# A change to a kernel

A Trainium2 kernel in Tile. Each change is traced through the code before it is run; then its result is given, and at the end why.

## The inputs

From the reference program:

~~~python
D_MODEL = 1024
BATCH = 1
SEQ = 256
DEPTH = 1
CHUNK = 64
N_HEADS_A = 4
HEAD_DIM_A = 64
WIDTH_A = N_HEADS_A * 2 * HEAD_DIM_A
Q_BLOCK = 128
N_HEADS_B = 8
HEAD_DIM_B = 64
WIDTH_B = N_HEADS_B * HEAD_DIM_B
N_PREV_CHUNKS = 8
REL_CLIP = 128
IN_COLS = 3 * WIDTH_A + 3 * WIDTH_B + 2 * D_MODEL
N_EXPERTS = 32
TOP_K = 4
D_FF = 1024
SWIGLU_ALPHA = 1.702
SWIGLU_LIMIT = 7.0
EXPERT_BLOCK = 128
DEEPNORM_ALPHA = (2 * DEPTH) ** 0.25
DEEPNORM_BETA = (8 * DEPTH) ** -0.25
LN_EPS = 1e-5
kernel_name = "hybrid_diffattn_chunkband_moe_deepnorm"
_drawn_inputs = setup_inputs
def setup_inputs(seed: int = 0) -> dict:
    key = jax.random.key(seed)
    ks = jax.random.split(key, 24)
    L, D, E, F = DEPTH, D_MODEL, N_EXPERTS, D_FF
    nrm = lambda k, shape: jax.random.normal(k, shape, jnp.float32)
    col_scale = np.ones((IN_COLS,), np.float32)
    col_scale[2 * WIDTH_A:3 * WIDTH_A] = DEEPNORM_BETA
    col_scale[3 * WIDTH_A + 2 * WIDTH_B:3 * WIDTH_A + 3 * WIDTH_B] = DEEPNORM_BETA
    return {
        "x": nrm(ks[0], (BATCH, SEQ, D)),
        "ln_in_g": 1.0 + 0.05 * nrm(ks[1], (D,)),
        "ln_in_b": 0.02 * nrm(ks[2], (D,)),
        "w_in": nrm(ks[3], (L, D, IN_COLS)) * (D ** -0.5) * jnp.asarray(col_scale),
        "b_gate": 0.02 * nrm(ks[4], (L, 2 * D)),
        "lambda_q1": 0.1 * nrm(ks[5], (L, HEAD_DIM_A)),
        "lambda_k1": 0.1 * nrm(ks[6], (L, HEAD_DIM_A)),
        "lambda_q2": 0.1 * nrm(ks[7], (L, HEAD_DIM_A)),
        "lambda_k2": 0.1 * nrm(ks[8], (L, HEAD_DIM_A)),
        "subln_w": 1.0 + 0.05 * nrm(ks[9], (L, 2 * HEAD_DIM_A)),
        "rel_bias": 0.1 * nrm(ks[10], (L, N_HEADS_B, 2 * REL_CLIP + 1)),
        "w_branch_a": nrm(ks[11], (L, WIDTH_A, D)) * (WIDTH_A ** -0.5) * DEEPNORM_BETA,
        "w_branch_b": nrm(ks[12], (L, WIDTH_B, D)) * (WIDTH_B ** -0.5) * DEEPNORM_BETA,
        "w_out": nrm(ks[13], (L, D, D)) * (D ** -0.5) * DEEPNORM_BETA,
        "ln1_g": 1.0 + 0.05 * nrm(ks[14], (L, D)),
        "ln1_b": 0.02 * nrm(ks[15], (L, D)),
        "w_router": nrm(ks[16], (L, D, E)) * (D ** -0.5),
        "b_router": 0.01 * nrm(ks[17], (L, E)),
        "w_exp_in": nrm(ks[18], (L, E, D, 2 * F)) * (D ** -0.5) * DEEPNORM_BETA,
        "b_exp_in": 0.01 * nrm(ks[19], (L, E, 2 * F)),
        "w_exp_out": nrm(ks[20], (L, E, F, D)) * (F ** -0.5) * DEEPNORM_BETA,
        "b_exp_out": 0.01 * nrm(ks[21], (L, E, D)),
        "ln2_g": 1.0 + 0.05 * nrm(ks[22], (L, D)),
        "ln2_b": 0.02 * nrm(ks[23], (L, D)),
    }
def setup_inputs(seed=0):
    import zlib
    import numpy as np
    out = dict(_drawn_inputs(seed))
    spreads = {}
    factors = {'b_gate': 8.0,
     'lambda_q1': 200.0,
     'lambda_k1': 4.376,
     'lambda_q2': 5.276,
     'lambda_k2': 7.898,
     'subln_w': 5.985,
     'rel_bias': 8.0,
     'w_branch_b': 3.266,
     'b_router': 21.388,
     'b_exp_in': 26.34,
     'b_exp_out': 8.0,
     'ln2_b': 2.913}
    for name, (base, spread) in spreads.items():
        noise = np.random.default_rng([zlib.crc32(name.encode()), seed]).standard_normal(out[name].shape)
        drawn = base * np.exp(spread * noise) if base else spread * noise
        out[name] = __import__('jax').numpy.asarray(drawn.astype(out[name].dtype))
    for name, factor in factors.items():
        out[name] = (out[name] * factor).astype(out[name].dtype)
    return out
~~~

## The kernel

This version passes the check below. Parts that the changes do not touch are left out, as marked.

~~~python
import math
from contextlib import ExitStack
import concourse.bass as bass
import concourse.tile as tile
from concourse import mybir
from concourse.masks import make_identity
from concourse._compat import with_exitstack
F32 = mybir.dt.float32
F32R = mybir.dt.float32r
BF16 = mybir.dt.bfloat16
I32 = mybir.dt.int32
AF = mybir.ActivationFunctionType
# ... lines 13 to 15 left out
PSUM = bass.MemoryType.PSUM
DRAM = bass.MemoryType.DRAM
P = 128
D = 1024
S = 256
NT = S // P
KC = D // P
HA = 4
HB = 8
DH = 64
NE = 32
FF = 1024
CAP = 64
HALF_CAP = 32
# ... lines 30 to 33 left out
ALPHA = 2.0 ** 0.25
# ... lines 35 to 46 left out
):
    nc = tc.nc
    V, A, G, T = nc.vector, nc.scalar, nc.gpsimd, nc.tensor
    const = ctx.enter_context(tc.tile_pool(name="const", bufs=1))
# ... lines 51 to 53 left out
    keep = ctx.enter_context(tc.tile_pool(name="keep", bufs=1))
    late = es_late.enter_context(tc.tile_pool(name="late", bufs=1, side="right"))
    heads = es_heads.enter_context(tc.tile_pool(name="heads", bufs=1, side="right"))
    early = es_early.enter_context(tc.tile_pool(name="early", bufs=1, side="right"))
    ps = ctx.enter_context(tc.tile_pool(name="ps", bufs=1, space=PSUM))
    n_bank = dict.fromkeys(("sc", "po", "mm", "tr"), 0)
    def bank(shape, name, tag):
        n_bank[tag] += 1
        return ps.tile(shape, F32, name=name, tag=f"{tag}{n_bank[tag] % 2}")
# ... lines 63 to 65 left out
    def turn_by_turn(shape, name):
        n_turn[0] += 1
        return keep.tile(shape, F32, name=name, tag=f"f{n_turn[0] % 4}")
# ... lines 69 to 83 left out
    def rsqrt_eps(pool, var, shape, name):
        ve = pool.tile(shape, F32, name=f"{name}_ve", tag="rs_ve", bufs=2)
        V.tensor_scalar(ve, var, LN_EPS, None, op0=ALU.add)
        r = pool.tile(shape, F32, name=f"{name}_r", tag="rs_r", bufs=2)
        pows.append(G.tensor_tensor(r, ve, nhalf[:, :shape[1]], op=ALU.pow))
        return r
    def ln_stats(halves, name, done=0):
        st = const.tile([P, 2, 6], F32, name=f"{name}_st", tag="ln_st", bufs=2)
        for j in range(2):
            V.bn_stats(st[:, j, :], halves[j])
        mv = const.tile([P, 2], F32, name=f"{name}_mv", tag="ln_mv", bufs=2)
        V.bn_aggr(mv, st)
        return mv[:, 0:1], rsqrt_eps(const, mv[:, 1:2], [P, 1], name)
    def ln_apply(halves, mu, r, g, b, dst):
        for j in range(2):
            c = slice(j * 512, (j + 1) * 512)
            V.scalar_tensor_tensor(dst[:, c], halves[j], mu, g[j], op0=ALU.subtract, op1=ALU.mult)
        for j in range(2):
            c = slice(j * 512, (j + 1) * 512)
            last = V.scalar_tensor_tensor(dst[:, c], dst[:, c], r, b[j], op0=ALU.mult, op1=ALU.add)
# ... lines 104 to 106 left out
    def split(hi, lo, src):
        A.copy(hi, src)
        return V.tensor_tensor(lo, src, hi, op=ALU.subtract)
# ... lines 110 to 112 left out
    F_TAGS = (keep, ("f0", 1), ("f1", 1))
    def split_w(src, name, tags=W_TAGS, eng=V):
# ... lines 115 to 117 left out
        for k in range(0, n, step):
            part = src[:, k:k + step, :]
            hi, lo = [tags[0].tile(list(part.shape), F32R, name=f"{name}_{k}_{i}", tag=t, bufs=bufs)
                      for i, (t, bufs) in enumerate(tags[1:])]
            A.copy(hi, part)
            (eng[k // step % len(eng)] if isinstance(eng, tuple) else eng).tensor_tensor(lo, part, hi, op=ALU.subtract)
            got += [(hi[:, i, :], lo[:, i, :]) for i in range(step)]
        return got
    def mm3(dst, a, b, first, last):
        T.matmul(dst, a[0], b[0], start=first, stop=False)
        T.matmul(dst, a[0], b[1], start=False, stop=False)
# ... lines 129 to 135 stand in the diff
        pw = ps.tile([P, P], F32, name="warm", tag=tag)
        for _ in range(n):
            T.matmul(pw, ident, ident, start=True, stop=True)
    head = ExitStack()
    head.enter_context(tc.manual_schedule(engines={ET.PE, ET.DVE, ET.Activation, ET.Pool, ET.SP}))
    xt = [turn_by_turn([P, D], f"x{t}") for t in range(NT)]
    gb_in = early.tile([4, 512], F32, name="gb_in", tag="obs")
    nc.sync.dma_start(xt[0], x[0, 0:P, :])
    nc.sync.dma_start(gb_in[0:2, :], ln_in_g.rearrange("(j c) -> j c", j=2))
    nc.sync.dma_start(gb_in[2:4, :], ln_in_b.rearrange("(j c) -> j c", j=2))
# ... lines 146 to 167 stand in the diff
    V.memset(nhalf, -0.5)
    V.memset(ones_row, 1.0)
    A.activation(ones_row, ones_row, AF.Exp, scale=0.0)
    stay_warm(8)
    sel = late.tile([4, 4, P], F32R, name="sel", tag="hT_lo")
    V.tensor_copy(sel, ident[0:4, 0:4, None].to_broadcast([4, 4, P]))
    gbs = [late.tile([4, 512], F32R, name=f"gbs{i}", tag=f"mg{i}") for i in range(2)]
    split(*gbs, gb_in)
    gb = [[bank([P, 512], f"gb_in{i}{j}", ("sc", "po")[i]) for j in range(2)] for i in range(2)]
# ... lines 177 to 180 left out
    stay_warm(8)
    hT = (const.tile([P, KC, S], F32R, name="hT_hi", tag="h1"), late.tile([P, KC, S], F32R, name="hT_lo", tag="hT_lo"))
    stats = [ln_stats(two(xt[0]), "ln0_0")]
    def centre(t, j):
        c = slice(j * 512, (j + 1) * 512)
        V.scalar_tensor_tensor(hr[t][j], xt[t][:, c], stats[t][0], gb[0][j], op0=ALU.subtract, op1=ALU.mult)
    def finish(t, j):
        V.scalar_tensor_tensor(hr[t][j], hr[t][j], stats[t][1], gb[1][j], op0=ALU.mult, op1=ALU.add)
    def turn(t, kk):
        pt = bank([P, 4, P], f"ht{t}_{kk}", "tr")
        for j in range(4):
            T.transpose(pt[:, j, :], hr[t][kk][:, j * P:(j + 1) * P], ident)
        hi, lo_ = [h[:, kk * 4:kk * 4 + 4, t * P:(t + 1) * P] for h in hT]
        A.copy(hi, pt)
        return lambda: V.tensor_tensor(lo_, pt, hi, op=ALU.subtract)
    pm_va = [bank([P, 512], f"pR2_{t}", "mm") for t in range(NT)]
    ws = {}
    def rows_part(t, k2):
        for a, b in ((0, 0), (1, 0), (0, 1)):
            for k in range(k2, k2 + 2):
                T.matmul(pm_va[t], hT[a][:, k, t * P:(t + 1) * P], ws[k2][k % 2][b],
                         start=(k == 0 and a == 0 and b == 0), stop=(k == KC - 1 and b == 1))
# ... lines 203 to 228 left out
    qa = early.tile([P, HA, S], F32, name="qa")
    ka = early.tile([P, HA, S], F32, name="ka")
    def first_split(u):
        w, c = ((w_qa, 0), (w_ka, 1))[u // 4]
        return split_w(w[:, :, u % 4 * P:(u % 4 + 1) * P], f"w{c}_{u % 4}", (A_TAGS, B_TAGS, W_TAGS, W_TAGS)[u % 4])
    def first_mm(u, ws):
        if u % 2 == 0:
            pm_first.append(bank([P, 2, S], f"pT{u // 4}_{u}", "mm"))
        for k in range(KC):
            mm3(pm_first[-1][:, u % 2, :], ws[k], [h[:, k, :] for h in hT], k == 0, k == KC - 1)
# ... lines 239 to 245 left out
    for t in range(NT):
        evac(t, va[:, t, :], pm_va[t])
    for u in range(4):
        fs.append(first_split(u + 2))
        first_mm(u, fs[u])
    bg = const.tile([P, 16], F32, name="bg")
# ... lines 252 to 257 stand in the diff
    V.tensor_copy(ext[:, 0:256], rb[:, 255::-1])
    V.tensor_copy(ext[:, 256:384], rb[:, 0:1].to_broadcast([HB, 128]))
    V.tensor_scalar(sub08, subw, 1.0 - LAM_INIT, None, op0=ALU.mult)
    lp = early.tile([1, 2, DH], F32, name="lp")
    V.tensor_tensor(lp, lamv[:, 0::2, :], lamv[:, 1::2, :], op=ALU.mult)
    ls = early.tile([1, 2], F32, name="ls")
    V.tensor_reduce(ls, lp, axis=AX.X, op=ALU.add)
    le = early.tile([1, 2], F32, name="le")
    A.activation(le, ls, AF.Exp)
    l1 = early.tile([1, 1], F32, name="l1")
    V.tensor_tensor(l1, le[:, 0:1], le[:, 1:2], op=ALU.subtract)
# ... lines 269 to 281 stand in the diff
        pt = bank([1, 2, NE], "rows_ps", "tr")
        for i in range(2):
            for k in range(KC):
                T.matmul(pt[:, i, :], g1p[:, i * KC + k:i * KC + k + 1], wr[:, k, :],
                         start=(k == 0), stop=(k == KC - 1))
        V.tensor_scalar(row[:, 0, :], pt[:, 0, :], -1.0, None, op0=ALU.mult)
        V.tensor_tensor(row[:, 1, :], pt[:, 1, :], br, op=ALU.add)
    def small_3():
        pt = bank([P, 2, NE], "rows_all", "tr")
        T.matmul(pt, ones_row, row, start=True, stop=True)
# ... lines 292 to 294 left out
    ones_f = early.tile([P, P], F32, name="ones_f", tag="osq")
# ... lines 296 to 302 left out
    V.scalar_tensor_tensor(ndist, dist, -1.0, dist, op0=ALU.mult, op1=ALU.min)
    bias_a = early.tile([P, HA, S], F32, name="bias_a")
    for h in range(HA):
        V.tensor_scalar(bias_a[:, h, :], ndist, 2.0 ** (-8.0 * (h + 1) / HA), None, op0=ALU.mult)
    V.memset(bias_a[0:64, :, 192:256], NEG)
    ext_d = dram.tile([HB, 384], F32, name="ext_d")
    bias_b = early.tile([P, HB, S], F32, name="bias_b")
# ... lines 310 to 344 left out
    def take(u):
# ... lines 346 to 353 left out
        else:
            for j in range(2):
                n = (c - 6) * 4 + i - 1 + j
                A.activation(gates(c - 6)[:, i - 1 + j, :], pm_of[c][:, j, :], AF.Identity if c == 9 else AF.Sigmoid,
                             bias=bg[:, n:n + 1])
# ... lines 359 to 373 left out
    class Probabilities:
# ... lines 375 to 379 left out
        def multiply(self, qT, kT, j0, hb, kind):
            t, n = self.t, self.n
            pm = [bank([P, hb, n], f"{self.name}_s{t}_{j0}_{c}", kind) for c in range(2)]
# ... lines 383 to 387 left out
        def less_max(self, j0, hb):
            t, n, pm = self.t, self.n, self.pm.pop(j0)
            if self.pr is None:
                if t == 0:
                    both = turn_by_turn([P, 2, 4, n], f"{self.name}_p{t}")
# ... lines 393 to 406 left out
        def sums(self):
            self.rs = early.tile([P, 2, 4], F32, name=f"{self.name}_rs{self.t}", tag="rsum", bufs=2)
# ... lines 409 to 436 left out
    def values_a(t):
        po = bank([P, HA, P], f"oa{t}", "po")
# ... lines 439 to 456 left out
        pt = bank([P, HA, P], f"oaT_ps{t}", "tr")
# ... lines 458 to 460 left out
        V.tensor_scalar(full, pt, sub08, None, op0=ALU.mult)
# ... lines 462 to 479 left out
    def values_b(t):
        po = bank([P, 4, P], f"ob{t}", "po")
# ... lines 482 to 504 left out
        11: [lambda: pb[1].multiply(qb(), kb(), 0, 2, "po"), lambda: pb[0].exps(0, 4)],
        12: [lambda: finish_a(1), lambda: pb[1].less_max(0, 2), lambda: divide_b(0)],
        13: [lambda: pb[1].multiply(qb(), kb(), 2, 2, "sc"), lambda: pb[1].exps(0, 2)],
# ... lines 508 to 516 left out
    for _ in range(5):
# ... lines 518 to 545 left out
    mid = ctx.enter_context(tc.tile_pool(name="mid", bufs=1))
    ring_b = ctx.enter_context(tc.tile_pool(name="ring_b", bufs=2))
    wo = [load_rows(w_out[0], i * 512, f"wo{i}", ring_a) for i in range(2)]
    g1_b = [mid.tile([P, 512], F32, name=f"g1_{n}", tag=f"t{4 + n}") for n in range(2)]
    b1_b = [mid.tile([P, 512], F32, name=f"b1_{n}", tag=f"t{6 + n}") for n in range(2)]
# ... lines 551 to 554 left out
    mgT = ([late.tile([P, 4, S], F32R, name=f"mgT_hi{i}", tag=f"mg{i}") for i in range(2)],
           [mgT_lo[:, i * 4:i * 4 + 4, :] for i in range(2)])
    for i in range(0, KC, 2):
        for b, (w, oT) in enumerate(((wba, oaT), (wbb, obT))):
            ws = split_w(w[:, :, i * P:(i + 2) * P], f"wb{b}_{i}")
            pm = bank([P, 2, S], f"br{i}_{b}", "mm")
# ... lines 561 to 567 left out
        V.tensor_tensor(full, full, g, op=ALU.add)
# ... lines 569 to 571 left out
    r1 = [keep.tile([P, D], F32, name=f"r1_{t}", tag=f"f{2 + t}") for t in range(NT)]
    pm = [[bank([P, 512], f"mo{t}_{n}", ("po", "sc")[n]) for t in range(NT)] for n in range(2)]
    def w_out_part(n, t, kk, ws):
        first, last = ((0, KC - 1), (4 + 2 * t, 3))[n]
        for k in range(kk, kk + len(ws)):
            mm3(pm[n][t], [m[k // 4][:, k % 4, t * P:(t + 1) * P] for m in mgT], ws[k - kk], k == first, k == last)
    def residual(n, t):
        c = slice(n * 512, (n + 1) * 512)
        V.scalar_tensor_tensor(r1[t][:, c], hr[t][n], ALPHA, pm[n][t], op0=ALU.mult, op1=ALU.add)
    slots = const.tile([P, 2, CAP], F32, name="slots")
    G.iota(slots, pattern=[[0, 2], [1, CAP]], base=1, channel_multiplier=0, allow_small_or_imprecise_dtypes=True)
    sel_be = const.tile([3 * NE, NE], BF16, name="sel_be")
    for i in range(3):
        V.tensor_copy(sel_be[i * NE:(i + 1) * NE, :], ident[i * NE:(i + 1) * NE, i * NE:(i + 1) * NE])
    alpha_id = const.tile([P, P], F32, name="alpha_id", tag="alpha_id")
    V.tensor_scalar(alpha_id, ident, ALPHA, None, op0=ALU.mult)
# ... lines 588 to 592 left out
    key_add = mid.tile([NE, NE], F32, name="key_add")
# ... lines 594 to 596 left out
    own_index = mid.tile([NE, 1], F32, name="own_index")
    G.iota(own_index, pattern=[[0, 1]], base=0, channel_multiplier=1, allow_small_or_imprecise_dtypes=True)
    place = mid.tile([NE, NE], F32, name="place")
# ... lines 600 to 603 left out
    by_place = mid.tile([NE, NE], F32, name="by_place")
    counts = mid.tile([NE, 1], F32, name="counts")
    sel_pl = mid.tile([3 * NE, NE], BF16, name="sel_pl")
    meta = mid.tile([1, NE + 1], I32, name="meta")
    room = mid.tile([1, NE + 1], F32, name="room")
    G.iota(room[:, 0:NE].rearrange("p (a b) -> p a b", b=2), pattern=[[0, NE // 2], [CAP - HALF_CAP, 2]], base=HALF_CAP,
           channel_multiplier=0, allow_small_or_imprecise_dtypes=True)
    G.memset(room[:, 0:1], float(CAP))
    G.memset(room[:, SECOND:SECOND + 1], float(CAP + HALF_CAP))
    G.memset(room[:, NE - 1:NE], float(HALF_CAP))
    cnt_pl = mid.tile([1, NE], I32, name="cnt_pl")
    top = const.tile([P, NT, 8], F32, name="top")
    first = const.tile([P, NT, 8], F32, name="first")
    V.memset(first, 3e38)
# ... lines 618 to 634 stand in the diff
    def choose(t):
        V.max(top[:, t, :], lg[:, t, :])
        V.tensor_copy(first[:, t, 0:4], top[:, t, 0:4])
        rep = const.tile([P, NE], F32, name=f"rep{t}", tag="rep", bufs=2)
        V.match_replace(rep, first[:, t, :], lg[:, t, :], 3e38)
        V.tensor_scalar(mask[:, t, :], rep, 3e38, None, op0=ALU.is_equal)
        V.tensor_scalar(mask_f[:, t, :], rep, 3e38, None, op0=ALU.is_equal)
    def ranks(t):
# ... lines 643 to 645 left out
        V.scalar_tensor_tensor(rank[:, t, :], pr[:, t, :], 1.0, mask_f[:, t, :], op0=ALU.add, op1=ALU.mult)
    def gate_exp(t):
        nmax = const.tile([P, 1], F32, name=f"nmax{t}", tag="nmax", bufs=2)
        V.tensor_scalar(nmax, top[:, t, 0:1], -1.0, None, op0=ALU.mult)
        ex = const.tile([P, NE], F32, name=f"ex{t}", tag="ex", bufs=2)
        A.activation(ex, lg[:, t, :], AF.Exp, bias=nmax)
        return ex
    def gate_values(t, ex):
        V.tensor_tensor(ex, ex, mask_f[:, t, :], op=ALU.mult)
        sm = const.tile([P, 1], F32, name=f"gs{t}", tag="gs", bufs=2)
        V.tensor_reduce(sm, ex, axis=AX.X, op=ALU.add)
        rs = const.tile([P, 1], F32, name=f"gr{t}", tag="gr", bufs=2)
        V.reciprocal(rs, sm)
# ... lines 659 to 689 stand in the diff
    ws1 = {4: split_w(wo_src(1, 4), "wo1_4", F_TAGS)}
    for kk in range(0, KC, 2):
        for k in range(2):
            for t in range(NT):
                w_out_part(0, t, kk + k, ws[kk][k:k + 1])
        if kk < 4:
            ws[kk + 4] = split_w(wo_src(0, kk + 4), f"wo0_{kk + 4}")
        else:
            ws1[kk - 4] = split_w(wo_src(1, kk - 4), f"wo1_{kk - 4}")
        if kk == 0:
            parts = const.tile([P, 2, 2, 512], F32R, name="wo1_6", tag="h1")
            split(parts[:, 0], parts[:, 1], wo_src(1, 6))
# ... lines 702 to 768 stand in the diff
    n_piece = [0]
    def piece(name):
        n_piece[0] += 1
        return wslot(order[(n_piece[0] - 1) % len(order)], name)
    be = keep.tile([3 * NE, 2 * FF], BF16, name="be", tag="f0")
    G.dma_start(be, be_d.rearrange("i (e a) c -> (i e) (a c)", e=NE))
    def width(pos):
        return CAP if pos < N_FIXED or (pos % 2 and pos < NE - 1) else HALF_CAP
    def room_of(pos):
        return width(pos) + (HALF_CAP if pos == SECOND else 0)
    def nth(pos):
        if pos == NE - 1:
            return NE - N_FIXED
        return (pos - 1) // 2 if width(pos) == CAP else 14 + pos // 2
# ... lines 783 to 787 left out
    def of_expert(w, e):
        return w[0, e] if isinstance(e, int) else w[0, bass.ds(e, 1)].rearrange("o r c -> (o r) c")
    def load_in(pos, e, tiles=None):
        w1 = []
        src = of_expert(w_exp_in, e).rearrange("(i p k) f -> i p k f", p=P, k=2)
        for i in range(4):
            w = (tiles[i] if tiles else piece(f"w1_{pos}_{i}")).rearrange("p (k f) -> p k f", k=2)
            nc.sync.dma_start(w, src[i])
            w1.append(w)
        return w1
    def load_out(pos, e, tiles=None):
        w2 = []
        src = of_expert(w_exp_out, e).rearrange("(i q p k) c -> i p q k c", q=2, p=P, k=2)
        for i in range(2):
            w = (tiles[i] if tiles else piece(f"w2_{pos}_{i}")).rearrange("p (q k c) -> p q k c", q=2, k=2)
# ... lines 803 to 811 left out
    def last_norm():
        rest = const.tile([3 * NE, P], F32, name="gb2_rest", tag="alpha_id")
        part = const.tile([3 * NE, P], BF16, name="gb2_part", tag="wrg")
# ... lines 815 to 826 left out
    def arrange(step):
        if step == 0:
            own = mid.tile([NE, 1], F32, name="key")
            V.tensor_tensor(keys[:, 1, :], keys[:, 0, :], ident[0:NE, 0:NE], op=ALU.mult)
            V.tensor_reduce(own, keys[:, 1, :], axis=AX.X, op=ALU.add)
            V.tensor_scalar(keys[:, 1, :], keys[:, 0, :], own, None, op0=ALU.is_gt)
            V.tensor_reduce(own, keys[:, 1, :], axis=AX.X, op=ALU.add)
            V.tensor_scalar(by_place, place, own, None, op0=ALU.is_equal)
        if step == 1:
            po = ps.tile([3 * NE, 3, NE], F32, name="order_ps", tag="tr1")
            T.matmul(po[0:1, 0, :], own_index, by_place, start=True, stop=True)
            V.tensor_copy(meta[:, 0:NE], po[0:1, 0, :])
            for i in range(3):
                T.matmul(po[i * NE:(i + 1) * NE, 1, :], ident[0:NE, 0:NE], by_place, start=True, stop=True)
            V.tensor_copy(sel_pl, po[:, 1, :])
            T.matmul(po[0:1, 2, :], counts, by_place, start=True, stop=True)
            V.tensor_copy(cnt_pl, po[0:1, 2, :])
            V.tensor_tensor(keys[0:1, 2, :], po[0:1, 2, :], room[:, 0:NE], op=ALU.is_gt)
            V.tensor_reduce(room[:, NE:], keys[0:1, 2, :], axis=AX.X, op=ALU.add)
            V.tensor_copy(meta[:, NE:], room[:, NE:])
        if step == 2:
            pt = ps.tile([NE, 2, NT, P], F32, name="tables", tag="tr0")
            for i, table in enumerate((rank, gate)):
                for t in range(NT):
                    T.transpose(pt[:, i, t, :], table[:, t, :], ident)
            A.copy(rankT, pt[:, 0])
            A.copy(gateT, pt[:, 1])
        if step == 3:
            pt = ps.tile([P, 2, NT, NE], F32, name="tables_pl", tag="tr1")
            for i, table in enumerate((rankT, gateT)):
                for t in range(NT):
                    T.matmul(pt[:, i, t, :], table[:, t, :], by_place, start=True, stop=True)
            V.tensor_copy(rank[:, :, N_FIXED:], pt[:, 0, :, N_FIXED:])
            V.tensor_copy(gate[:, :, N_FIXED:], pt[:, 1, :, N_FIXED:])
# ... lines 861 to 872 left out
    def onehots(pos, base, w, rk, tag="t6"):
        oh = mid.tile([P, NT, w], F32, name=f"oh{pos}_{base}", tag=tag)
# ... lines 875 to 882 left out
    def gather_rows(pos, base, w, oh):
        n = D * w // P
        px = ps.tile([P, n], F32, name=f"px{pos}_{base}", tag="tr0")
# ... lines 886 to 890 left out
    def gathered(pos, base, px):
        xr = keep.tile(list(px.shape), F32, name=f"xr{pos}_{base}", tag="t0")
        A.copy(xr, px)
        return xr
    def scatter_matrix(pos, base, og, st):
        pst = ps.tile([P, NT, P], F32, name=f"pst{pos}_{base}", tag="tr0")
        for t in range(NT):
            T.transpose(pst[:, t, :], og[:, t], ident)
        V.tensor_copy(st, pst)
    def gather_T(pos, base, w, xr, xe=None):
        n = P // w
        m = KC // n
        pt = ps.tile([P, m, P], F32, name=f"pxt{pos}_{base}", tag="tr0")
        xv = xr.rearrange("r (i p j) -> r i j p", p=P, j=2)
        for q in range(m):
            T.transpose(pt[:, q, :], xv[:, q // 2, q % 2, :], ident)
        if xe is None:
            xe = keep.tile([P, KC, w], F32, name=f"xe{pos}_{base}", tag="t1")
        A.copy(xe.rearrange("p (n m) s -> p n m s", n=n), pt.rearrange("p m (n s) -> p n m s", n=n))
        return xe
    def spread(i):
        pb = ps.tile([P, 512], F32, name=f"gb2_{i}", tag="tr0")
# ... lines 913 to 915 left out
        A.copy((g2, b2)[i // 2][i % 2], pb)
    def gemm1(pos, base, w, xe, w1, before=None):
        n = P // w
        c = FF // n
        if w == CAP:
            gu = [ps.tile([P, c], F32, name=f"gu{pos}_{base}_{i}", tag=f"mm{i}") for i in range(2)]
        else:
            both = ps.tile([P, 2, c], F32, name=f"gu{pos}_{base}", tag=f"mm{0 if base else pos % 2}")
            gu = [both[:, i, :] for i in range(2)]
        def add(lhsT, rows, first, last):
            if w == CAP:
                for i in range(2):
                    for q in range(n):
                        T.matmul(gu[i][q * w:(q + 1) * w, :], lhsT, rows[:, i, q * c:(q + 1) * c], start=first, stop=last)
            else:
                for q in range(n):
                    T.matmul(both[q * w:(q + 1) * w], lhsT, rows[:, :, q * c:(q + 1) * c], start=first, stop=last)
        def biases(first):
            sel = sel_be if pos < N_FIXED else sel_pl
            add(sel[:, pos:pos + 1].to_broadcast([3 * NE, w]), be.rearrange("p (i f) -> p i f", i=2), first, not first)
        late_biases = pos == 0 and base == 0
        if not late_biases:
            biases(True)
# ... lines 939 to 945 stand in the diff
        return gu
    def act(pos, base, gu, both=None, sg=None):
        c = gu[0].shape[-1]
        if both is None:
            both = keep.tile([P, 2, c], F32, name=f"a{pos}_{base}", tag="f1")
            sg = keep.tile([P, c], F32, name=f"sg{pos}_{base}", tag="t2")
        g, u = both[:, 0, :], both[:, 1, :]
        V.tensor_scalar(g, gu[0], SW_LIMIT, None, op0=ALU.min)
        A.activation(sg, g, AF.Sigmoid, scale=SW_ALPHA)
        V.tensor_scalar(u, gu[1], SW_LIMIT, -SW_LIMIT, op0=ALU.min, op1=ALU.max)
        V.scalar_tensor_tensor(u, u, 1.0, g, op0=ALU.add, op1=ALU.mult)
        V.tensor_tensor(u, u, sg, op=ALU.mult)
        return u
    def act_T(pos, base, w, a, aT=None):
        m = KC * w // P
        pt = ps.tile([P, m, P], F32, name=f"pt{pos}_{base}", tag="tr0" if base else "tr1")
        av = a.rearrange("r (q p j) -> r q j p", p=P, j=2)
        for q in range(m):
            T.transpose(pt[:, q, :], av[:, q // 2, q % 2, :], ident)
        if aT is None:
            aT = keep.tile([P, m, P], F32, name=f"aTe{pos}_{base}", tag="t3")
        A.copy(aT, pt)
        return aT
    def gemm2(pos, base, w, aT, w2):
        py = ps.tile([P, 512], F32, name=f"py{pos}_{base}", tag="tr0" if base else "tr1")
        for i in range(2):
            for m in range(4):
                q, j = (m // 2, m % 2) if w == CAP else (m % 2, m // 2)
                f = 2 * i + q
                lhsT = aT[:, 2 * q + j, i * w:(i + 1) * w] if w == CAP else aT[:, j, f * w:(f + 1) * w]
                for n in range(2):
                    r = n * 64 + (0 if w == CAP else q * w)
                    T.matmul(py[r:r + w, :], lhsT, w2[i][:, q, j, n * 512:(n + 1) * 512],
                             start=(i == 0 and (m == 0 or w < CAP and m < 2)),
                             stop=(i == 1 and (m == 3 or w < CAP and m > 1)))
        return py
# ... lines 982 to 992 stand in the diff
            own = keep.tile([P, D], F32, name=f"own{pos}_{base}", tag="f2")
            self.both = own[:, 0:512].rearrange("p (i c) -> p i c", i=2)
            self.y = own[:, 0:512]
            self.og = own[:, 512:768].rearrange("p (t s) -> p t s", t=NT)
            self.st = own[:, 768:1024].rearrange("p (t s) -> p t s", t=NT)
            more = mid.tile([P, 512], F32, name=f"more{pos}_{base}", tag="t7")
            self.xe = more[:, 0:256].rearrange("p (k s) -> p k s", k=KC)
            self.aT = more[:, 0:256].rearrange("p (j s) -> p j s", j=2)
            self.sg = more[:, 256:512]
        def gather(self):
            rk = shifted(*self.at)
            oh = onehots(*self.at, HALF_CAP, rk)
            gated(self.at[0], HALF_CAP, rk, self.og)
            self.xr = gather_rows(*self.at, HALF_CAP, oh)
        def turn(self):
            gather_T(*self.at, HALF_CAP, self.xr, self.xe)
        def first(self, w1):
            self.a = act(*self.at, gemm1(*self.at, HALF_CAP, self.xe, w1), self.both, self.sg)
        def second(self, w2):
            scatter_matrix(*self.at, self.og, self.st)
            py = gemm2(*self.at, HALF_CAP, act_T(*self.at, HALF_CAP, self.a, self.aT), w2)
            A.copy(self.y, py)
        def add(self):
            scatter(self.st, self.y)
    BRANCHING = [ET.PE, ET.Activation, ET.DVE, ET.SP]
    def beyond():
        again = [piece(f"again{i}") for i in range(4)]
        with tc.If(n_beyond > 0, preferred_fallthrough_block=False):
            for pos in range(NE):
# ... lines 1022 to 1026 left out
                with ExitStack() as nest:
                    for base in bases:
                        nest.enter_context(tc.If(n_e > base, preferred_fallthrough_block=False))
                        e = expert(pos)
                        block = Further(pos, base)
                        block.gather()
                        block.turn()
# ... lines 1034 to 1039 stand in the diff
    rankT = keep.tile([NE, NT, P], F32, name="rankT", tag="t3")
    y_of = keep.tile([P, 2, 512], F32, name="y", tag="f3")
# ... lines 1042 to 1049 stand in the diff
        w1, w2 = load(pos)
        if pos:
            results(y_of[:, (pos - 1) % 2], py)
        if not more:
            beyond()
            g2 = two(keep.tile([P, D], F32, name="g2", tag="f2"))
# ... lines 1056 to 1063 stand in the diff
            if not more and 0 < k < 5:
                spread(k - 1)
        gu = gemm1(pos, 0, w, xe, w1, before)
        a = act(pos, 0, gu)
        if pos == SECOND:
# ... lines 1069 to 1075 stand in the diff
            output_biases()
            last_norm()
        scatter_matrix(pos, 0, og, st_of[:, pos % 2])
        aT = act_T(pos, 0, w, a)
        if more:
            xe = gather_T(pos + 1, 0, width(pos + 1), xr)
        if pos + 1 == SECOND:
            block = Further(SECOND, CAP)
            block.gather()
        py = gemm2(pos, 0, w, aT, w2)
        if pos + 1 == SECOND:
            block.turn()
        if pos == SECOND:
# ... lines 1089 to 1095 stand in the diff
            r = slice(n * 64, n * 64 + 64)
            T.matmul(acc[t][n], st[r, t, :], y[r, :], start=False, stop=True)
    r2 = piece("r2")[:, 0:2 * D].rearrange("p (t n c) -> p t n c", t=NT, n=2)
# ... lines 1099 to 1105 stand in the diff
    def finished(t, n):
        V.scalar_tensor_tensor(r2[:, t, n], r2[:, t, n], m[t][1], b2[n], op0=ALU.mult, op1=ALU.add)
    def store(t, n, eng=nc.sync):
        eng.dma_start(out[0, t * P:(t + 1) * P, n * 512:(n + 1) * 512], r2[:, t, n])
    normal_on_pool(r2[:, 0, 0], acc[0][0], m[0], g2[0], b2[0], "ln2_shift")
    centred(0, 1)
    centred(1, 0)
# ... lines 1113 to 1116 left out
    store(0, 0, A)
# ... lines 1118 to 1122 left out
_INS = ["x", "ln_in_g", "ln_in_b", "w_in", "b_gate", "lambda_q1", "lambda_k1", "lambda_q2", "lambda_k2",
        "subln_w", "rel_bias", "w_branch_a", "w_branch_b", "w_out", "ln1_g", "ln1_b",
        "w_router", "b_router", "w_exp_in", "b_exp_in", "w_exp_out", "b_exp_out", "ln2_g", "ln2_b"]
_OUTS = [((1, 256, 1024), "float32")]
def kernel(**inputs):
# ... lines 1128 to 1138 left out
    for i, (shape, dtype) in enumerate(_OUTS):
# ... lines 1140 to 1146 left out
~~~

## The check

Each version is built for the chip and then run in the instruction-level simulator with its race detector on. The run must end, and the outputs must be finite and agree with the reference within bounds. A version can fail by a data race, a semaphore race, a deadlock, NaN or inf, wrong values, a read of memory that it has not written, or a refusal by the build. The simulator fills memory that was never written with NaN and refuses most reads of bytes that still belong to an earlier tile. Tile gives a tile its slot at its first write; tiles of one tag take their slots in the order in which the code first writes them, while other ready work may be reordered; a deadlock over slots is found when the kernel is built.

## Change 1, to the kernel above

~~~diff
--- before.py
+++ after.py
@@ -129,7 +129,7 @@
         return T.matmul(dst, a[1], b[0], start=False, stop=last)
     ident = const.tile([P, P], F32, name="ident")
     nhalf = const.tile([P, 8], F32, name="nhalf")
-    ones_row = const.tile([1, P], F32, name="ones_row")
+    ones_row = early.tile([1, P], F32, name="ones_row")
     hr = [[keep.tile([P, 512], F32, name=f"hr{t}{j}", tag=f"t{2 * t + j}") for j in range(2)] for t in range(NT)]
     va = early.tile([P, NT, 512], F32, name="va")
     def stay_warm(n, tag="tr1"):
@@ -146,22 +146,21 @@
     nc.sync.dma_start(xt[1], x[0, P:S, :])
     w_va, w_qa = load_w_in(2, parts=2), load_w_in(0)
     rb = early.tile([HB, 2 * REL + 1], F32, name="rb")
-    bg_row = early.tile([16, P], F32, name="bg_row")
     subw = early.tile([P, 1], F32, name="subw")
     lamv = early.tile([1, 4, DH], F32, name="lamv")
     wr = early.tile([P, KC, NE], F32, name="wr")
     br = early.tile([1, NE], F32, name="br")
-    gb1 = early.tile([2 * KC, P], F32, name="gb1")
+    few = early.tile([16, 2 * P], F32, name="few")
     be_f = early.tile([P, 512], F32, name="be_f", tag="be_f")
     nc.sync.dma_start(rb, rel_bias[0])
-    nc.sync.dma_start(bg_row, b_gate[0].rearrange("(c p) -> c p", p=P))
+    nc.sync.dma_start(few[8:16, :], b_gate[0].rearrange("(c p) -> c p", p=2 * P))
     nc.sync.dma_start(subw, subln_w.rearrange("o p -> p o"))
     for i, v in enumerate((lambda_q1, lambda_k1, lambda_q2, lambda_k2)):
         nc.sync.dma_start(lamv[:, i, :], v)
     nc.sync.dma_start(wr, w_router[0].rearrange("(k p) e -> p k e", p=P))
     nc.sync.dma_start(br, b_router)
-    nc.sync.dma_start(gb1[0:KC, :], ln1_g[0].rearrange("(k p) -> k p", p=P))
-    nc.sync.dma_start(gb1[KC:, :], ln1_b[0].rearrange("(k p) -> k p", p=P))
+    nc.sync.dma_start(few[0:4, :], ln1_g[0].rearrange("(i c) -> i c", i=4))
+    nc.sync.dma_start(few[4:8, :], ln1_b[0].rearrange("(i c) -> i c", i=4))
     nc.sync.dma_start(be_f, b_exp_in[0].rearrange("e (a c) -> (e a) c", c=512))
     w_ka = load_w_in(1)
     make_identity(nc, ident)
@@ -252,6 +251,7 @@
     sub08 = const.tile([P, 1], F32, name="sub08")
     nlam = const.tile([P, 1], F32, name="nlam")
     g1p = early.tile([P, 2 * KC], F32, name="g1p")
+    g1e = const.tile([P, 2, KC], F32, name="g1e")
     wrg = const.tile([P, KC, NE], F32, name="wrg", tag="wrg")
     rows = const.tile([P, 2, NE], F32, name="rows")
     ext = early.tile([HB, 384], F32, name="ext")
@@ -269,13 +269,16 @@
     l2 = early.tile([1, 1], F32, name="l2")
     V.tensor_scalar(l2, l1, LAM_INIT, -1.0, op0=ALU.add, op1=ALU.mult)
     def small_1():
-        pt = bank([P, 16 + 2 * KC + 1], "small", "tr")
-        T.transpose(pt[:, 0:16], bg_row, ident[0:16, 0:16])
-        T.transpose(pt[:, 16:16 + 2 * KC], gb1, ident[0:2 * KC, 0:2 * KC])
-        T.matmul(pt[:, 16 + 2 * KC:], ones_row, l2, start=True, stop=True)
-        V.tensor_copy(bg, pt[:, 0:16])
-        V.tensor_copy(g1p, pt[:, 16:16 + 2 * KC])
-        V.tensor_copy(nlam, pt[:, 16 + 2 * KC:])
+        pt = bank([P, 16 + 4 * KC + 1], "small", "tr")
+        for h in range(2):
+            T.transpose(pt[:, h * 16:h * 16 + 16], few[:, h * P:(h + 1) * P], ident[0:16, 0:16])
+            T.transpose(pt[:, 32 + h * 8:40 + h * 8], few[0:8, h::2], ident[0:8, 0:8])
+        T.matmul(pt[:, 16 + 4 * KC:], ones_row, l2, start=True, stop=True)
+        both = pt[:, 0:32].rearrange("p (h r) -> p h r", h=2)
+        V.tensor_copy(bg.rearrange("p (r h) -> p h r", h=2), both[:, :, 8:16])
+        V.tensor_copy(g1p.rearrange("p (r h) -> p h r", h=2), both[:, :, 0:8])
+        V.tensor_copy(g1e.rearrange("p v (i h) -> p h (v i)", h=2), pt[:, 32:48].rearrange("p (h r) -> p h r", h=2))
+        V.tensor_copy(nlam, pt[:, 16 + 4 * KC:])
     row = early.tile([1, 2, NE], F32, name="row")
     def small_2():
         V.tensor_tensor(wrg, wr, g1p[:, 0:KC, None].to_broadcast([P, KC, NE]), op=ALU.mult)
@@ -618,17 +621,26 @@
     pl = bank([P, NT, NE], "pl", "mm")
     pr = bank([P, NT + 1, NE], "pr", "mm")
     pc = pr[:, NT, :]
+    fold = const.tile([P, NE], F32, name="fold")
+    for i in range(4):
+        V.tensor_copy(fold[i * NE:(i + 1) * NE, :], ident[i * NE:(i + 1) * NE, i * NE:(i + 1) * NE])
     def residual_sum(t, q):
         T.matmul(acc[t][q // 2][:, q % 2 * 256:q % 2 * 256 + 256], alpha_id, h1[:, t, q * 256:(q + 1) * 256],
-                 start=(q % 2 == 0), stop=False)
-    def turn_r(t, kk):
-        pt = bank([P, 4, P], f"rt{t}_{kk}", "tr")
+                 start=False, stop=False)
+    def turn_r(t, kk, part=slice(0, 4)):
+        js = range(4)[part]
+        pt = bank([P, len(js), P], f"rt{t}_{kk}_{js[0]}", "tr")
+        for i, j in enumerate(js):
+            T.transpose(pt[:, i, :], r1[t][:, (kk * 4 + j) * P:(kk * 4 + j + 1) * P], ident)
+        A.copy(rT[kk][:, part, t * P:(t + 1) * P], pt)
+    def logits_part(t, kk):
         for j in range(4):
-            T.transpose(pt[:, j, :], r1[t][:, (kk * 4 + j) * P:(kk * 4 + j + 1) * P], ident)
-        A.copy(rT[kk][:, :, t * P:(t + 1) * P], pt)
-    def logits_part(t, kk):
-        for k in range(kk * 4, kk * 4 + 4):
-            T.matmul(pl[:, t, :], rT[kk][:, k % 4, t * P:(t + 1) * P], wrg[:, k, :], start=(k == 0), stop=(k == KC - 1))
+            T.matmul(p4[j * NE:(j + 1) * NE, t, :], wrg[:, kk * 4 + j, :], rT[kk][:, j, t * P:(t + 1) * P],
+                     start=(kk == 0), stop=(kk == 1))
+    def logits_fold(t):
+        l4 = keep.tile([P, P], F32, name=f"l4_{t}", tag="t0")
+        A.copy(l4, p4[:, t, :])
+        T.matmul(pl[:, t, :], l4, fold, start=True, stop=True)
     def logits(t, mu, rs):
         V.scalar_tensor_tensor(lg[:, t, :], rows[:, 0, :], mu, pl[:, t, :], op0=ALU.mult, op1=ALU.add)
         V.scalar_tensor_tensor(lg[:, t, :], lg[:, t, :], rs, rows[:, 1, :], op0=ALU.mult, op1=ALU.add)
@@ -659,31 +671,40 @@
         V.tensor_scalar(gate[:, t, :], ex, rs, None, op0=ALU.mult)
     def onehot(e, t, oh, rk):
         V.tensor_scalar(oh[:, t, :], slots[:, 0, :], rk, None, op0=ALU.is_equal)
-    def gather_part(t, px, oh):
-        for n in range(2):
-            T.matmul(px[n * 64:(n + 1) * 64, :], oh[:, t, :], h1[:, t, n * 512:(n + 1) * 512],
-                     start=(t == 0), stop=(t == NT - 1))
-    def h1_centre(t, j, mu):
-        c = slice(j * 512, (j + 1) * 512)
-        V.scalar_tensor_tensor(h1[:, t, c], r1[t][:, c], mu, g1_b[j], op0=ALU.subtract, op1=ALU.mult)
-    def h1_finish(t, j, rs):
-        c = slice(j * 512, (j + 1) * 512)
-        V.scalar_tensor_tensor(h1[:, t, c], h1[:, t, c], rs, b1_b[j], op0=ALU.mult, op1=ALU.add)
+    def gather_part(t):
+        for k in range(KC):
+            i, j = k // 2, k % 2
+            T.matmul(px[:, k, :], h1[:, t, i * 256 + j:(i + 1) * 256:2], oh[:, t, :],
+                     start=(t == 0 and k == 0), stop=(t == NT - 1 and k == KC - 1))
+    def normal(t, m, js):
+        for j in js:
+            c = slice(j * 512, (j + 1) * 512)
+            A.activation(h1[:, t, c], r1[t][:, c], AF.Identity, bias=m[2], scale=m[1])
+    def shifted_mean(t, m):
+        shift = const.tile([P, 1], F32, name=f"ln1_shift{t}", tag="shift", bufs=2)
+        V.scalar_tensor_tensor(shift, m[0], -1.0, m[1], op0=ALU.mult, op1=ALU.mult)
+        return m + (shift,)
+    def h1_finish():
+        for t in range(NT):
+            for j in range(2):
+                c = slice(j * 512, (j + 1) * 512)
+                V.tensor_tensor(h1[:, t, c], h1[:, t, c], g1_b[j], op=ALU.mult)
+                V.tensor_tensor(h1[:, t, c], h1[:, t, c], b1_b[j], op=ALU.add)
     def wo_src(n, kk):
         return wo[kk // 4][:, kk % 4:kk % 4 + 2, n * 512:(n + 1) * 512]
-    def bn(t, j):
-        V.bn_stats(ln1_st[:, t, j, :], r1[t][:, j * 512:(j + 1) * 512])
+    def bn(t, i, n):
+        V.bn_stats(ln1_st[t][:, i // n, :], r1[t][:, i * 256:(i + n) * 256])
     def aggregate(t, st, name):
         mv = const.tile([P, 2], F32, name=f"{name}_mv{t}", tag="ln_mv", bufs=2)
-        V.bn_aggr(mv, st[:, t])
+        V.bn_aggr(mv, st[t])
         return mv[:, 0:1], rsqrt_eps(const, mv[:, 1:2], [P, 1], f"{name}_{t}")
     def normal_on_pool(dst, src, m, g, b, name):
-        shift = const.tile([P, 1], F32, name=name, tag="shift")
+        shift = const.tile([P, 1], F32, name=name, tag="shift", bufs=2)
         V.scalar_tensor_tensor(shift, m[0], -1.0, m[1], op0=ALU.mult, op1=ALU.mult)
         A.activation(dst, src, AF.Identity, bias=shift, scale=m[1])
         G.tensor_tensor(dst, dst, g, op=ALU.mult)
         G.tensor_tensor(dst, dst, b, op=ALU.add)
-    ln1_st = const.tile([P, NT, 2, 6], F32, name="ln1_st", tag="ln1_st")
+    ln1_st = [const.tile([P, 2 + 2 * t, 6], F32, name=f"ln1_st{t}") for t in range(NT)]
     in_order = ExitStack()
     in_order.enter_context(tc.manual_schedule(engines={ET.PE, ET.DVE, ET.Activation, ET.Pool}))
     ws = {kk: split_w(wo_src(0, kk), f"wo0_{kk}") for kk in (0, 2)}
@@ -702,67 +723,80 @@
             ws1[6] = [(parts[:, 0, i, :], parts[:, 1, i, :]) for i in range(2)]
     for t in range(NT):
         residual(0, t)
-        bn(t, 0)
+    bn(0, 0, 2)
+    bn(1, 0, 1)
+    bn(1, 1, 1)
     for kk in (4, 6, 0, 2):
         w_out_part(1, 0, kk, ws1[kk])
     residual(1, 0)
-    bn(0, 1)
+    bn(0, 2, 2)
     m0 = aggregate(0, ln1_st, "ln1")
-    w_out_part(1, 1, 6, ws1[6])
-    h1 = const.tile([P, NT, D], F32, name="h1", tag="h1")
-    for j in range(2):
-        h1_centre(0, j, m0[0])
-    for j in range(2):
-        h1_finish(0, j, m0[1])
-    w_out_part(1, 1, 4, ws1[4])
+    p4 = bank([P, NT, P], "p4", "po")
+    px = bank([P, KC, CAP], "px0_0", "po")
+    def last_part(q, k):
+        c = slice(q * 256, (q + 1) * 256)
+        a, b = [m[k // 4][:, k % 4, P:2 * P] for m in mgT], ws1[k // 2 * 2][k % 2]
+        mm3(pm[1][1][:, c], a, [v[:, c] for v in b], k == 6, k == 3)
+    def last_residual(q):
+        c = slice(q * 256, (q + 1) * 256)
+        d = slice(512 + q * 256, 512 + (q + 1) * 256)
+        V.scalar_tensor_tensor(r1[1][:, d], hr[1][1][:, c], ALPHA, pm[1][1][:, c], op0=ALU.mult, op1=ALU.add)
+        bn(1, 2 + q, 1)
+    for k in (6, 7, 4, 5, 0, 1, 2, 3):
+        last_part(0, k)
+    m0 = shifted_mean(0, m0)
+    last_residual(0)
     rT = [keep.tile([P, 4, S], F32, name=f"rT{i}", tag=f"f{i}") for i in range(2)]
-    w_out_part(1, 1, 0, ws1[0])
     turn_r(0, 0)
     turn_r(0, 1)
-    w_out_part(1, 1, 2, ws1[2][:1])
-    turn_r(1, 0)
-    w_out_part(1, 1, 3, ws1[2][1:])
+    for k in (6, 7, 4, 5):
+        last_part(1, k)
+    h1 = const.tile([P, NT, D], F32, name="h1", tag="h1")
     logits_part(0, 0)
     logits_part(0, 1)
-    residual(1, 1)
-    turn_r(1, 1)
-    bn(1, 1)
+    turn_r(1, 0)
+    last_part(1, 0)
+    last_part(1, 1)
+    logits_fold(0)
+    last_part(1, 2)
+    turn_r(1, 1, slice(0, 2))
+    last_part(1, 3)
+    normal(0, m0, (0, 1))
+    logits(0, m0[0], m0[1])
+    last_residual(1)
     m1 = aggregate(1, ln1_st, "ln1")
-    logits(0, *m0)
+    logits_part(1, 0)
+    turn_r(1, 1, slice(2, 4))
     choose(0)
-    normal_on_pool(h1[:, 1, 512:], r1[1][:, 512:], m1, g1_b[1], b1_b[1], "ln1_shift")
-    ex0 = gate_exp(0)
-    h1_centre(1, 0, m1[0])
-    logits_part(1, 0)
     logits_part(1, 1)
+    m1 = shifted_mean(1, m1)
     ranks(0)
-    acc = [[bank([P, 512], f"acc{t}{n}", ("po", "sc")[t]) for n in range(2)] for t in range(NT)]
-    residual_sum(0, 0)
-    residual_sum(0, 1)
-    residual_sum(0, 2)
-    logits(1, *m1)
-    oh = mid.tile([P, NT, CAP], F32, name="oh0_0", tag="t4")
+    oh = keep.tile([P, NT, CAP], F32, name="oh0_0", tag="t2")
     onehot(0, 0, oh, rank[:, 0, 0:1])
+    logits_fold(1)
+    gather_part(0)
+    logits(1, m1[0], m1[1])
+    normal(1, m1, (0, 1))
     choose(1)
-    h1_finish(1, 0, m1[1])
-    px = bank([P, 512], "px0_0", "tr")
-    gather_part(0, px, oh)
+    stay_warm(3, "tr0")
     ranks(1)
-    residual_sum(0, 3)
     for t in range(NT):
         T.matmul(pc, ones_b, mask[:, t, :], start=(t == 0), stop=(t == NT - 1))
     onehot(0, 1, oh, rank[:, 1, 0:1])
-    residual_sum(1, 0)
-    gather_part(1, px, oh)
+    gather_part(1)
+    xe0 = [keep.tile([P, 4, CAP], F32, name=f"xe0_{i}", tag=f"t{1 - i}") for i in range(2)]
+    for k in range(4):
+        V.tensor_scalar(xe0[0][:, k, :], px[:, k, :], g1e[:, 0, k:k + 1], g1e[:, 1, k:k + 1], op0=ALU.mult, op1=ALU.add)
+        A.activation(xe0[1][:, k, :], px[:, k + 4, :], AF.Identity, scale=g1e[:, 0, k + 4:k + 5],
+                     bias=g1e[:, 1, k + 4:k + 5])
     keys = const.tile([NE, 4, NE], F32, name="keys", tag="wrg")
     V.scalar_tensor_tensor(keys[:, 0, :], pc[0:NE, :], float(NE), key_add, op0=ALU.mult, op1=ALU.add)
     V.tensor_tensor(keys[:, 1, :], pc[0:NE, :], ident[0:NE, 0:NE], op=ALU.mult)
     V.tensor_reduce(counts, keys[:, 1, :], axis=AX.X, op=ALU.add)
-    ex1 = gate_exp(1)
-    gate_values(0, ex0)
-    gate_values(1, ex1)
-    residual_sum(1, 1)
-    residual_sum(1, 2)
+    ex = [gate_exp(t) for t in range(NT)]
+    for t in range(NT):
+        gate_values(t, ex[t])
+    acc = [[bank([P, 512], f"acc{t}{n}", ("po", "sc")[t]) for n in range(2)] for t in range(NT)]
     es_late.close()
     ring_c = ctx.enter_context(tc.tile_pool(name="ring_c", bufs=2, side="right"))
     order = (ring_b,) * 2 + (ring_a,) * 3 + (ring_d,) + (ring_a,) * 2 + (ring_c,) * 2
@@ -939,7 +973,7 @@
         for k in range(KC):
             if before:
                 before(k)
-            add(xe[:, k, :], w1[k // 2][:, k % 2, :].rearrange("p (i f) -> p i f", i=2), late_biases and k == 0,
+            add(xe[k // 4][:, k % 4, :] if isinstance(xe, list) else xe[:, k, :], w1[k // 2][:, k % 2, :].rearrange("p (i f) -> p i f", i=2), late_biases and k == 0,
                 not late_biases and k == KC - 1)
         if late_biases:
             biases(False)
@@ -982,11 +1016,11 @@
     def results(y, py):
         A.copy(y[:, 0:256], py[:, 0:256])
         V.tensor_copy(y[:, 256:], py[:, 256:])
-    def scatter(st, y):
+    def scatter(st, y, first=False):
         for t in range(NT):
             for n in range(2):
                 r = slice(n * 64, n * 64 + 64)
-                T.matmul(acc[t][n], st[r, t, :], y[r, :], start=False, stop=False)
+                T.matmul(acc[t][n], st[r, t, :], y[r, :], start=first, stop=False)
     class Further:
         def __init__(self, pos, base):
             self.at = pos, base
@@ -1034,6 +1068,8 @@
                         block.first(load_in(pos, e, again))
                         block.second(load_out(pos, e, again))
                         block.add()
+    arrange(0)
+    h1_finish()
     work = mid.tile([P, 512], F32, name="og", tag="t5")
     og = work[:, 0:256].rearrange("p (t s) -> p t s", t=NT)
     gateT = work[0:NE, 256:512].rearrange("p (t s) -> p t s", t=NT)
@@ -1042,8 +1078,7 @@
     st_of = mid.tile([P, 2, NT, P], F32, name="st", tag="t4")
     on_sp = ExitStack()
     on_sp.enter_context(tc.manual_schedule(engines={ET.SP}))
-    xe = gather_T(0, 0, CAP, gathered(0, 0, px))
-    residual_sum(1, 3)
+    xe = xe0
     for pos in range(NE):
         more = pos + 1 < NE
         w = width(pos)
@@ -1056,8 +1091,6 @@
             b2 = [mid.tile([P, 512], F32, name=f"b2_{n}", tag=f"t{6 + n}") for n in range(2)]
         gated(pos, w, shifted(pos, 0), og)
         oh = onehots(pos + 1, 0, width(pos + 1), shifted(pos + 1, 0)) if more else None
-        if pos == 0:
-            arrange(0)
         def before(k):
             if pos == 0 and k in (3, 5, 7):
                 arrange(k // 2)
@@ -1069,7 +1102,11 @@
             block.first(w1)
         xr = gather_rows(pos + 1, 0, width(pos + 1), oh) if more else None
         if pos:
-            scatter(st_of[:, (pos - 1) % 2], y_of[:, (pos - 1) % 2])
+            scatter(st_of[:, (pos - 1) % 2], y_of[:, (pos - 1) % 2], pos == 1)
+        if pos == 8:
+            for t in range(NT):
+                for q in range(4):
+                    residual_sum(t, q)
         if pos == 20:
             n_beyond = nc.values_load(meta[0:1, NE:NE + 1], engines=BRANCHING, min_val=0, max_val=NE)
         if pos == 12:
@@ -1089,7 +1126,7 @@
             block.second(w2)
             block.add()
     y, st = y_of[:, (NE - 1) % 2], st_of[:, (NE - 1) % 2]
-    bs = const.tile([P, NT, 2, 6], F32, name="ln2_st", tag="ln1_st")
+    bs = [const.tile([P, 2, 6], F32, name=f"ln2_st{t}", tag=f"ln1_st{t}") for t in range(NT)]
     results(y, py)
     for t in range(NT):
         for n in range(2):
@@ -1099,7 +1136,7 @@
     m = []
     for t in range(NT):
         for n in range(2):
-            V.bn_stats(bs[:, t, n, :], acc[t][n])
+            V.bn_stats(bs[t][:, n, :], acc[t][n])
         m.append(aggregate(t, bs, "ln2"))
     def centred(t, n):
         V.scalar_tensor_tensor(r2[:, t, n], acc[t][n], m[t][0], g2[n], op0=ALU.subtract, op1=ALU.mult)
~~~

### Trace

1. Hunks in order.
- `ones_row` moves from `const` to `early`.
- `bg_row` and `gb1` merge into `few` [16, 256].
- New `g1e` [P, 2, 8] in `const`.
- `small_1`: four transposes and one matmul into 49 columns of a "tr" bank.
- New `fold`; `residual_sum` never starts a group; `turn_r` takes parts; logits go through `p4`, `l4` (t0), `pl`.
- `gather_part` writes `px` transposed; `normal` on ScalarE; `h1_finish` later; `shift` bufs=2; `ln1_st` per t.
- New order; `p4`, `px` on "po"; `last_part` halves in one "sc" bank; `oh` on keep t2; `xe0` on t1, t0.
- `gemm1` accepts a list; `scatter` takes `first`.
- `arrange(0)`, `h1_finish()` before the loop; residual at pos 8; `bs` per t.

2. Layout of `few`. Rows 0-3 hold ln1_g, 4-7 ln1_b, 8-15 b_gate; all 16 rows are written by the three DMAs. After the transposes `both[p,h,r] = few[r, h*128+p]`. Then `bg[p,2r+h] = b_gate[256r+128h+p]`, chunk n = 2r+h; n=15 gives 1920+p, correct. `g1p[p,2r+h]`: r=0..3 gain chunks 0-7, r=4..7 bias chunks at 8-15, as `small_2` indexes. `g1e[p,v,2i+h] = few[4v+i, 2p+h]`, feature 256i+2p+h; `(v i)` merges since v steps 8 and i steps 2 four times. Columns 0-31, 32-47 and 48 fill 16+4*8+1 = 49. Nothing accumulates in this bank.

3. `ones_row` in `early`. The last printed readers are `small_1` and `small_3`, which also read `l2` and `row`, both `early` tiles, so it lives long enough for them. Whether the left-out lines read it later cannot be seen. Space: `early` gains 512 B, `const` loses 512 B and gains about 300 B; no total can be formed.

4. Two groups in `pm[1][1]`. Does the second start spoil the first? q=0 runs k = 6,7,4,5,0,1,2,3 with `k == 6` first and `k == 3` last, and is complete before `last_part(1, 6)`. The Trainium skill, "PSUM — Partial Sum Buffer", states that a starting matmul clears the written-bits of the bank and leaves the data. Columns 0-255 get no further matmul. q=1 covers 6,7,4,5, then 0,1, then 2, then 3: eight k. `last_residual(0)` reads the bank on VectorE and precedes the q=1 writes in the code; both name one tile, where Tile serializes two engines on a bank.

5. Slots f0, f1. `ws1[4]` sits on `F_TAGS` (f0, f1, one slot each). `turn_r(0, 0)` now writes `rT[0]` (f0) before `last_part(1, 4)` and `(1, 5)` read `ws1[4]`. Is that a cycle? ScalarE's copy stalls for the slot. TensorE runs the transposes of (0,0) into one "tr" bank and (0,1) into the other, so neither needs that copy. Next on TensorE come k = 6,7,4,5, whose operands were split earlier and whose bank needs only `last_residual(0)` on VectorE; that follows `shifted_mean(0)`, which needs only GpSimd's pow. After k=5 f0 and f1 free, both copies run, and only then do `logits_part(0, 0)` and `turn_r(1, 0)` need them. The chain has no loop.

6. Tag "h1". `parts` is last read at `last_part(1, 7)`; the first write of `h1` is `normal(0, ...)`, later in the code, and no TensorE instruction before k=7 depends on it.

7. Logits. `p4[j*32:(j+1)*32, t, :]` gets `wrg[:, kk*4+j, :]` (128×32) against `rT` (128×128): start at kk=0, add at kk=1. Each j is its own quadrant starting at 0/32/64/96, which matches the column-tile rule in the Trainium skill, "TensorE: Matmul & The Clock Gate". t=0 ends before the start of t=1. Inputs: `turn_r(1, 1, slice(0, 2))` reads r1[1] columns 512-767, written by `last_residual(0)`; `slice(2, 4)` reads 768-1023 after `last_residual(1)`; `logits_part(1, 1)` follows both. `fold` stacks four 32×32 identities, so `pl[tok,e]` sums the four j. `logits(t)` follows `logits_fold(t)` for both t.

8. Statistics. t=0: `bn(0,0,2)` entry 0 over 0-511, `bn(0,2,2)` entry 1 over 512-1023. t=1: entries 0..3 over four equal 256-column pieces, all written before `m1 = aggregate`. `ln_mv`, `rs_r` and `shift` have two slots for m0 and m1; the ln2 tiles arrive after their last readers. `normal` gives r·rs − mu·rs, and `h1_finish` applies gain and bias.

9. `px` is 8×64×4 = 2048 B, one bank. The matmul t=0, k=0 clears the bits on all quadrants; k=1..7 find clear bits and overwrite; t=1 adds on set bits. No other tile shares the bank while it is live. lhsT column p is feature 256i+2p+j, the row order `(i p k)` of `w1` and the index of `g1e`. `normal(0)` precedes `gather_part(0)` and `normal(1)` precedes `gather_part(1)`. Unused slots now hold the bias instead of zero: finite values, multiplied out by the gate matrix, whose builder `gated` is left out. VectorE and ScalarE both read `px`, again one tile under Tile's bank ordering; pointer scalars are fp32 in SBUF.

10. In-place `h1_finish` comes after the gathers in the code, so expert 0 gets gain and bias once, through `g1e`; `gather_rows` for pos 1 onward and `residual_sum` come later and see finished rows.

11. Remaining tags. keep t0: hr00, l4_0, l4_1, xe0[1], then `xr` after `gemm1(0)`. t1: hr01, xe0[0], then `xe`. t2: hr10, `oh`, `sg`. mid t4-t7: `g1_b`, `b1_b` are last read in `h1_finish`, placed before the writes of `og` (t5), `oh` (t6), `st` (t4). "po": pm00, pm01, p4, px, acc00, acc01; p4 frees at `logits_fold(1)`, px at the `xe0` copies, both before pos 1. `keys` takes "wrg" after `logits_part(1, 1)`. Every successor follows its predecessor's last reader.

12. `acc`. The first write is `scatter(..., pos == 1)` with start, a full [128, 512] per bank, four separate banks, so the two row tiles never share one. `block.add()` at pos == SECOND stands after the scatter in the loop body; the value of SECOND is left out, and `pos + 1 == SECOND` needs it to be at least 1. `residual_sum` at pos 8 adds on set bits over q = 0..3. `beyond()` and `output_biases()` come later.

13. Weighing. No printed line yields a certain fault. The riskiest new access is the write of `rT` into f0/f1 ahead of the last reads of `ws1[4]`; the loop `for k in (6, 7, 4, 5): last_part(1, k)`, placed before any TensorE reader of `rT`, closes it. Residual risks, in the order met: space or a late use of `ones_row` at the build, then a slot cycle through left-out lines. The forecast is a pass.

Verdict before the run: it passes the check (chance of passing: 77 in 100).

### Result

The version passed the check.

## Why change 1 passed

A near version failed with a data race:

~~~text
PsumBankConflict: PSUM bank conflict (core 0): PE WRITE(small_503) and the earlier PE WRITE(small_503) both use PSUM bank 0, partitions 0-31, and nothing orders them: the earlier instruction is PE instruction #210 and engine PE is only synchronized with PE instructions through #136. PSUM collision: two Tensor Engine matmuls from different row tiles (stationary operands at SBUF partitions 32 and 0, tiling mode 32x128) write the same PSUM bank quadrant (partitions 0-127 and 0-127) without ordering. The PE array runs different row tiles of one tiling mode concurrently; on trn2 this is NRT error 1004 (PSUM_COLLISION) at 4 or more fp32 columns per matmul and silently wrong sums at 1-2 columns.
[cut]
~~~

From that version to this one (the hunks that bear on the fault; 3 others are left out):

~~~diff
--- before.py
+++ after.py
@@ -151,9 +151,8 @@
     wr = early.tile([P, KC, NE], F32, name="wr")
     br = early.tile([1, NE], F32, name="br")
-    few = early.tile([40, 2 * P], F32, name="few")
-    gb1, bg_row = few[0:KC, :], few[32:40, :]
+    few = early.tile([16, 2 * P], F32, name="few")
     be_f = early.tile([P, 512], F32, name="be_f", tag="be_f")
     nc.sync.dma_start(rb, rel_bias[0])
-    nc.sync.dma_start(bg_row, b_gate[0].rearrange("(c p) -> c p", p=2 * P))
+    nc.sync.dma_start(few[8:16, :], b_gate[0].rearrange("(c p) -> c p", p=2 * P))
     nc.sync.dma_start(subw, subln_w.rearrange("o p -> p o"))
     for i, v in enumerate((lambda_q1, lambda_k1, lambda_q2, lambda_k2)):
@@ -273,14 +272,11 @@
         pt = bank([P, 16 + 4 * KC + 1], "small", "tr")
         for h in range(2):
-            T.transpose(pt[:, h * 8:h * 8 + 8], bg_row[:, h * P:(h + 1) * P], ident[32:40, 32:40])
-        ways = gb1.rearrange("v (h p) -> v h p", h=2), gb1.rearrange("v (p j) -> v j p", j=2)
-        for i in range(4):
-            T.transpose(pt[:, 16 + i * KC:16 + (i + 1) * KC], ways[i // 2][:, i % 2, :], ident[0:KC, 0:KC])
+            T.transpose(pt[:, h * 16:h * 16 + 16], few[:, h * P:(h + 1) * P], ident[0:16, 0:16])
+            T.transpose(pt[:, 32 + h * 8:40 + h * 8], few[0:8, h::2], ident[0:8, 0:8])
         T.matmul(pt[:, 16 + 4 * KC:], ones_row, l2, start=True, stop=True)
-        V.tensor_copy(bg.rearrange("p (r h) -> p h r", h=2), pt[:, 0:16].rearrange("p (h r) -> p h r", h=2))
-        for i, to in enumerate((g1p, g1e.rearrange("p v k -> p (v k)"))):
-            at = 16 + i * 2 * KC
-            V.tensor_copy(to.rearrange("p (v i h) -> p h v i", v=2, h=2),
-                          pt[:, at:at + 2 * KC].rearrange("p (h v i) -> p h v i", h=2, v=2))
+        both = pt[:, 0:32].rearrange("p (h r) -> p h r", h=2)
+        V.tensor_copy(bg.rearrange("p (r h) -> p h r", h=2), both[:, :, 8:16])
+        V.tensor_copy(g1p.rearrange("p (r h) -> p h r", h=2), both[:, :, 0:8])
+        V.tensor_copy(g1e.rearrange("p v (i h) -> p h (v i)", h=2), pt[:, 32:48].rearrange("p (h r) -> p h r", h=2))
         V.tensor_copy(nlam, pt[:, 16 + 4 * KC:])
     row = early.tile([1, 2, NE], F32, name="row")
~~~

The place a run shows to be fragile is `small_1`, where five TensorE writes go into one PSUM tile, `pt = bank([P, 16 + 4 * KC + 1], "small", "tr")`. The deciding rule comes from the Trainium skill, "PSUM — Partial Sum Buffer": TensorE writes from different row tiles may not use one bank at the same time, and software must order them. The message states the same rule, with error 1004 on trn2.

The near version placed the gate bias at `few[32:40, :]` and transposed it with `ident[32:40, 32:40]`, while the `gb1` transposes read from partition 0. The message names two PE writes of `small_503`, stationary operands at partitions 32 and 0, bank 0. It does not quote the lines, but the `bg_row` transposes are the only printed writes of that tile with operands at partition 32; the other write is one of those from partition 0.

The passing version closes this with `few = early.tile([16, 2 * P], F32, name="few")` and the load into `few[8:16, :]`. The operands `few[:, h * P:(h + 1) * P]`, `few[0:8, h::2]`, `ident[0:16, 0:16]`, `ident[0:8, 0:8]`, `ones_row` and `l2` all start at partition 0. All five writes come from one row tile, so the pair of row tiles that the message reports no longer exists in this bank. On a chip: not run.

The trace in hindsight. No step reached the risk the near version exposes. Step 2 recounted the layout of `few` correctly (49 columns) but closed on accumulation and never checked the row tile of the five writes. Step 13 named f0/f1 as riskiest; step 5 closed that from printed lines.

Resting on left-out lines or assumption: step 3 (later readers of `ones_row`, space), step 9 (`gated`; Tile's bank ordering, also step 4), step 11 (other users of the tags), step 12 (SECOND, `output_biases`). The pass settles space, `ones_row`'s lifetime and the slot cycle for the build, and the values for these inputs in the simulator only.

To carry over. When small parameter loads are merged into one SBUF tile and transposed into one PSUM tile, check the start partition of every TensorE operand. Writes into one bank quadrant from different row tiles of one tiling mode, such as starts 0 and 32, are not ordered by the queue and collide unless software orders them.
